# A change to a kernel

A Trainium2 kernel in raw Bass. Each change is traced through the code before it is run; then its result is given, and at the end why.

## The inputs

From the reference program:

~~~python
D_MODEL = 1024
BATCH = 1
SEQ = 256
DEPTH = 2
CHUNK = 64
Q_BLOCK = 128
NORM_EPS = 1e-6
POOL_WIDTH = D_MODEL // 4
POOL_GROUPS = 4
POOL_GROUP_DIM = POOL_WIDTH // POOL_GROUPS
POOL_WINDOWS = (2, 4, 8, 16)
CONV_WIDTH = D_MODEL // 4
CONV_K = 3
SGU_WIDTH = D_MODEL // 4
SGU_GROUPS = 4
SGU_GROUP_DIM = SGU_WIDTH // SGU_GROUPS
SGU_SEG = 128
DIFF_HEADS = 4
DIFF_QK_DIM = 64
DIFF_V_DIM = 2 * DIFF_QK_DIM
ATTN_WIDTH = DIFF_HEADS * DIFF_V_DIM
REL_BUCKETS = 32
REL_MAX_DIST = 128
N_SOFTMAX_MAPS = 2 * DIFF_HEADS
N_BRANCH = 4
D_FF = 2816
N_EXPERTS = 8
TOP_K = 2
D_FF_EXPERT = 3584
N_DENSE = (DEPTH + 1) // 2
N_MOE = DEPTH // 2
OFF_POOL = 0
OFF_CONV = OFF_POOL + POOL_WIDTH
OFF_SGU = OFF_CONV + 3 * CONV_WIDTH
OFF_ATTN = OFF_SGU + 2 * SGU_WIDTH
OFF_GATE = OFF_ATTN + 3 * ATTN_WIDTH
IN_COLS = OFF_GATE + N_BRANCH * D_MODEL
N_MEM = 256
GROUP_WIDTH = 512
D_MIX = 4 * GROUP_WIDTH
RET_HEADS = 4
RET_HEAD_DIM = 128
RET_CHUNK = 128
ROPE_BASE = 10000.0
SSD_HEADS = 8
def setup_inputs(seed=0):
    out = dict(first_inputs(seed))
    for name, value in second_inputs(seed + 1).items():
        if name != "x":
            out[name + "_2"] = value
    return out
def setup_inputs(seed=0):
    import zlib
    import numpy as np
    out = dict(_drawn_inputs(seed))
    spreads = {}
    factors = {'sgu_ln_g': 3.755,
     'k_norm_g': 2.695,
     'post_norm_g_2': 3.976,
     'conv_b_2': 3.446,
     'd_skip_2': 8.0,
     'ssd_norm_g_2': 5.257,
     'mem_norm_g_2': 8.0}
    for name, (base, spread) in spreads.items():
        noise = np.random.default_rng([zlib.crc32(name.encode()), seed]).standard_normal(out[name].shape)
        drawn = base * np.exp(spread * noise) if base else spread * noise
        out[name] = jnp.asarray(drawn.astype(out[name].dtype))
    for name, factor in factors.items():
        out[name] = (out[name] * factor).astype(out[name].dtype)
    return out
~~~

## The kernel

This version passes the check below. Parts that the changes do not touch are left out, as marked.

~~~python
import math
from contextlib import ExitStack
import numpy as np
import concourse.bass as bass
from concourse import mybir
F32 = mybir.dt.float32
U32 = mybir.dt.uint32
I32 = mybir.dt.int32
F32R = mybir.dt.float32r
ALU = mybir.AluOpType
ACT = mybir.ActivationFunctionType
AX = mybir.AxisListType
P = 128
SEQ, D = 256, 1024
TB = SEQ // P
KC = D // P
LAYERS = 2
EPS = 1e-6
WIDE = 512
NEG = -1e30
POOL_W, POOL_WINDOWS, GRP = 256, (2, 4, 8, 16), 64
HEADS, QK = 4, 64
MAPS = 2 * HEADS
BUCKETS, MAX_DIST, CHUNK = 32, 128, 64
ATTN = 512
OFF_CONV, OFF_SGU, OFF_ATTN, OFF_GATE = 256, 1024, 1536, 3072
D_FF, EXPERTS, D_EXP = 2816, 8, 3584
FF_PAIRS = [(j * WIDE, min(WIDE, D_FF - j * WIDE)) for j in range(-(-D_FF // WIDE))]
EX_PAIRS = D_EXP // WIDE
FF_CH, EX_CH = D_FF // P, D_EXP // P
REL = 384
HD = 128
TRI = SEQ + P
SSD_H, SSD_P = 8, 64
CONV2 = 4
# ... lines 36 to 42 stand in the diff
NSLOT = 5
NBANK = 8
TILE = 4096
NHIGH = 3
def common_constants():
    i = np.arange(P)
    t, s = i[:, None], i[None, :]
    parts = [t == s, t + s == P - 1, t <= s, t < s, t >= s, np.ones((P, P)), np.broadcast_to(s, (P, P))]
    return np.concatenate([np.asarray(x, np.float32) for x in parts], axis=1)
def first_constants():
    t, s = np.arange(SEQ)[:, None], np.arange(SEQ)[None, :]
    parts = []
    for w in POOL_WINDOWS:
        m = ((t <= s) & (t > s - w)) / np.minimum(s + 1, w) - (t == s)
        parts += [m[0:P], m[P:SEQ]]
    q, k = np.arange(P)[:, None] + P, np.arange(SEQ)[None, :]
    parts.append(np.where(q // CHUNK >= k // CHUNK, 0.0, NEG))
    return np.concatenate([np.asarray(x, np.float32) for x in parts], axis=1)
def bucket_columns():
    rel = np.arange(REL) - (SEQ - 1)
    nb = BUCKETS // 2
    exact = nb // 2
    n = np.abs(rel)
    nf = np.maximum(n, 1).astype(np.float32)
    large = exact + (np.log(nf / np.float32(exact)) / np.float32(math.log(MAX_DIST / exact))
                     * np.float32(nb - exact)).astype(np.int32)
    b = np.where(rel > 0, nb, 0) + np.where(n < exact, n, np.minimum(large, nb - 1))
    return (np.arange(BUCKETS)[:, None] == b[None, :]).astype(np.float32)
def second_constants():
    key = np.arange(P)[:, None]
    query = np.arange(SEQ)[None, :]
    cut = lambda f: np.concatenate([f(key, query), f(key + P, query[:, P:])], axis=1)
    parts = [cut(lambda k, q: np.where(k < q, 0.0, NEG)), cut(lambda k, q: np.where(k <= q, 0.0, NEG))]
    inv = 10000.0 ** (-np.arange(0, HD, 2, dtype=np.float32) / HD)
    ang = np.arange(SEQ, dtype=np.float32)[:, None] * inv.astype(np.float32)[None, :]
    cos, sin = np.cos(ang), np.sin(ang)
    for b in range(TB):
        parts.append(np.concatenate([cos[b * P:b * P + P]] * 2, axis=1))
    for b in range(TB):
        parts.append(np.concatenate([-sin[b * P:b * P + P], sin[b * P:b * P + P]], axis=1))
    for h in range(4):
        lg = math.log(1.0 - 2.0 ** (-5.0 - h))
        parts.append(cut(lambda k, q, lg=lg: np.where(k <= q, np.exp((q - k) * lg), 0.0) * HD ** -0.5))
    return np.concatenate([np.asarray(x, np.float32) for x in parts], axis=1)
class Ring:
    def __init__(self, n, credit=0):
        self.n, self.used, self.place, self.credit, self.next = n, [0] * n, {}, credit, 0
        self.told, self.telling = [0] * n, {}
    def lay(self, names, trips=1, kept=(), silent=(), offsets=None):
        order, held, s = [], set(), self.next
        if offsets is not None:
            order = [(s + k) % self.n for k in offsets]
        for name in names[len(order):]:
            while s in held:
                s = (s + 1) % self.n
            order.append(s)
            if name[:2] in kept or name[0] in kept:
                held.add(s)
# ... lines 101 to 103 left out
        for name, s in zip(names, order):
            assert name not in self.place, name
# ... lines 106 to 116 left out
    def before(self, name, i=None):
# ... lines 118 to 124 left out
def first_tiles(l):
    w = [("Q", l), ("K", l), ("V", l), ("UV", l), ("A", l), ("C", l), ("BR1", l)]
# ... lines 127 to 138 left out
def expert_slots():
    count = 3 * EX_PAIRS
    assert count % NSLOT == 1 and count // NSLOT == NSLOT - 1
# ... lines 142 to 204 left out
    "LM0 LM1 AR0 SQ0 SQ1 AM0 AM1 LM2 LM3 PY0 AR1 SK0 SK1 PM0 PM1 AM2 AM3 PY1 AR2 SV0 SV1 "
    "PM2 PM3 LS0 PY2 AR3 SG0 SG1 LS1 TS0 PY3 YM0 YM1 RQ0 RQ1 PS0 LS2 TS1 RK0 RK1 PS1 LS3 TS2 YD0 YD1 "
    "RV0 RV1 PS2 TS3 QR0 QR1 RG0 RG1 PS3 KR0 KR1 OY00 OY01 OY10 OY11 LR0 LR1 YS0 YS1 "
    "LR2 LR3 PR0 PR1 PR2 PR3 YR0 YR1").split()
def last_job(tile):
    kind = tile if isinstance(tile, str) else tile[0]
    if isinstance(tile, str):
        special = {"X0": "XB1", "X1": "XB3", "DT": "DT", "O0": "OY11", "O1": None, "O2": None, "O3": None}
        return special[tile] if tile in special else tile + "1"
    if kind in ("EG", "EU"):
        return tile
    if kind == "ED":
        return ("Y", tile[1], 1) if tile[2] == EX_PAIRS - 1 else None
    if kind == "FD":
        return ("FD", 1, 1) if tile[1] == len(FF_PAIRS) - 1 else None
    if kind in ("BR1", "BR2", "BR3"):
        return ("M", tile[1], int(kind[2]), 1, 1)
    return {"UV": ("SV", tile[-1]), "A": ("BG", tile[-1]), "C": ("HN", tile[-1])}.get(kind, (*tile, 1))
def closing(names):
    return {last_job(name): name for name in names if last_job(name) is not None}
def kernel_program(nc, t):
    tiles, banks = Ring(NSLOT), Ring(NBANK)
    closes = {}
    for names in (first_tiles(0), first_tiles(1), expert_tiles("m"), expert_tiles("f"), SECOND_TILES):
        closes.update(closing(names))
    for l in range(LAYERS):
        tiles.lay(first_tiles(l))
        banks.lay(first_jobs(l), silent=closes)
        if l == 0:
            banks.lay(ffn_jobs(), kept=("FD",), silent=closes)
    banks.lay([("RT",), ("RK",), ("GX0", "m", 0), ("GX0", "m", 1)])
    tiles.lay(expert_tiles("m"), EXPERTS, offsets=expert_slots())
    banks.lay(expert_jobs("m"), EXPERTS, kept=("Y",), silent=closes)
    banks.lay([("SCL", "m", b, n) for b in range(TB) for n in range(2)])
    banks.lay(norm_jobs("E"))
    tiles.lay(SECOND_TILES, LAYERS)
    banks.lay(SECOND_JOBS, LAYERS, kept=("OY",), silent=closes)
    tiles_f, banks_f = Ring(NSLOT, F_CREDIT), Ring(NBANK, F_CREDIT)
    banks_f.lay([("GX0", "f", 0), ("GX0", "f", 1)])
    tiles_f.lay(expert_tiles("f"), EXPERTS, offsets=expert_slots())
    banks_f.lay(expert_jobs("f"), EXPERTS, kept=("Y",), silent=closes)
    banks_f.lay([("SCL", "f", b, n) for b in range(TB) for n in range(2)])
    ctx = ExitStack()
    with ctx:
        def sb(name, shape, dt=F32):
            return ctx.enter_context(nc.sbuf_tensor(name, shape, dt))
        def sem(name):
            return ctx.enter_context(nc.semaphore(name))
        def placed(name, shape, dt=F32):
            at = -(-nc.sbuf_base // 32) * 32
            return sb(name, shape, dt), at
        def rounded(name, shape, at):
            return nc.alloc_sbuf_tensor_at(name, [P, *shape], F32R, offset=at)
        ring, ring_at = placed("ring", [P, NSLOT, TILE])
        h = sb("h", [P, TB, D])
        xs = sb("xs", [P, TB, D])
        xT, xT_at = placed("xT", [P, KC, SEQ])
        consts = sb("consts", [P, 7, P])
        ident, flip, le, lt, ge, ones, slots_row = (consts[:, k, :] for k in range(7))
# ... lines 264 to 269 stand in the diff
            def __init__(self, at=0):
                self.at = at
            def __call__(self, *shape):
                n = math.prod(shape)
                v = arena[:, self.at:self.at + n]
                self.at += n
                assert self.at <= ARENA, self.at
                return shaped(v, *shape)
        def shaped(v, *shape):
            if len(shape) == 1:
                return v
            names = "abcd"[:len(shape)]
            return v.rearrange(f"p ({' '.join(names)}) -> p {' '.join(names)}",
                               **{k: s for k, s in zip(names[1:], shape[1:])})
        def flat(v):
            names = "abcd"[:len(v.shape) - 1]
            return v.rearrange(f"p {' '.join(names)} -> p ({' '.join(names)})")
        def over(v, n):
            return v.unsqueeze(len(v.shape)).to_broadcast([*v.shape, n])
        def under(v, n):
            return v.unsqueeze(1).to_broadcast([v.shape[0], n, *v.shape[1:]])
        A = Views()
        pool_m = A(4, TB, SEQ)
        chunk_mask = A(SEQ)
        bias = A(MAPS, SEQ)
        pool_wd = A(LAYERS, 2, P)
        sgu_w = A(LAYERS, 4, P)
        sgu_b = A(LAYERS, 2, P)
        ln_row = A(LAYERS, 256)
        small = A(LAYERS, 32)
        lam_row = A(LAYERS, 4, QK)
        router = A(KC, EXPERTS)
        mark = A.at
        a_in = A(TB, 256)
        yaT = shaped(flat(a_in), 2, SEQ)
        poolT = A(2, SEQ)
        bgT = A(2, SEQ)
        cgT = A(2, SEQ)
        ybT = cgT
        zT = A(2, SEQ + 2)
        uT = A(2, SEQ)
        vg = A(TB, 256)
        o_sq = flat(vg)
        ycT = A(2, SEQ)
        sguT = A(4, P)
        q_n = A(TB, ATTN)
        k_n = A(TB, ATTN)
        v_t = A(TB, ATTN)
        qT = A(HEADS, SEQ)
        kT = A(HEADS, SEQ)
        o_t = q_n
        ydT = shaped(flat(k_n), HEADS, SEQ)
        lgt = A(2, 2, SEQ)
        prb = A(2, 2, SEQ)
        mixp = A(2, SEQ)
        mixT = A(2, TB, P)
        gate = A(2, TB, WIDE)
        sq_t = shaped(flat(gate), 4, ATTN)
        merged = A(TB, D)
        brev = shaped(flat(merged), MAPS, SEQ)
        rel_hot = flat(lgt)[0:BUCKETS, 0:REL]
        rel_tab = flat(lgt)[0:BUCKETS, REL:REL + MAPS]
        rel_vec = flat(lgt)[0:MAPS, 400:400 + REL]
        tiny = A(128)
        B = Views(mark)
        hidT = B(FF_CH, SEQ)
        silu = B(2, TB, WIDE)
        hid = B(2, TB, WIDE)
        E = Views()
        w_low = rounded("w_low", [NSLOT, TILE], ring_at)
        w_high = rounded("w_high", [NHIGH, TILE], arena_at + 4 * E.at)
        E(NHIGH, TILE)
        hid_high = rounded("hid_high", [EX_CH, P], arena_at + 4 * E.at)
        E(EX_CH, P)
        hid_low = rounded("hid_low", [EX_CH, P], arena_at + 4 * E.at)
        E(EX_CH, P)
        silu_e = E(2, WIDE)
        hid_e = E(2, WIDE)
        sel = E(TB, P)
        selw = E(TB, P)
        selT = E(TB, P)
        y_e = E(2, WIDE)
# ... lines 352 to 364 stand in the diff
        memT = C(KC, SEQ)
        kmT = C(4, SEQ)
        qmT = C(4, SEQ)
        vm = C(TB, 512)
        gm = C(TB, 512)
        xbc = C(8, SEQ + 4)
        xz = C(2 * TB, 512)
        xh, zs = xz[:, 0:TB, :], xz[:, TB:2 * TB, :]
        q2T = C(4, SEQ)
        k2T = C(4, SEQ)
        v2 = C(TB, 512)
        g2 = C(TB, 512)
        yT = C(16, SEQ)
# ... lines 378 to 383 stand in the diff
        rope_t = shaped(flat(xs[:, 0:1, :]), 2, 512)
        memS = shaped(flat(yT)[:, 0:TB * D], TB, D)
        cacc2 = shaped(flat(yT)[:, 2048:2048 + 4 * SEQ], 2, 2, SEQ)
        cb = [w1[:, 2, :], w1[:, 3, :]]
        sbw = shaped(flat(xbc)[:, 0:4 * TRI], 4, TRI)
        rq = shaped(flat(kmT), TB, 512)
        rk = shaped(flat(qmT), TB, 512)
        yr = shaped(flat(q2T), TB, 512)
        yo = shaped(flat(xz), TB, D)
        bank = [ctx.enter_context(nc.psum_tensor(f"bank{k}", [P, WIDE], F32)) for k in range(NBANK)]
        bias_dram = nc.dram_tensor("bias_by_distance", [MAPS, REL], F32, kind="Internal")
        tile_full = [sem(f"tile_full{k}") for k in range(NSLOT)]
        tile_free = [sem(f"tile_free{k}") for k in range(NSLOT)]
        bank_full = [sem(f"bank_full{k}") for k in range(NBANK)]
        bank_free = [sem(f"bank_free{k}") for k in range(NBANK)]
        f_tile_full = [sem(f"f_tile_full{k}") for k in range(NSLOT)]
        f_tile_free = [sem(f"f_tile_free{k}") for k in range(NSLOT)]
        f_bank_full = [sem(f"f_bank_full{k}") for k in range(NBANK)]
        f_bank_free = [sem(f"f_bank_free{k}") for k in range(NBANK)]
        x_in, common_in, first_in, zeroed = sem("x_in"), sem("common_in"), sem("first_in"), sem("zeroed")
        vec_ready, vec_out, brev_in = sem("vec_ready"), sem("vec_out"), sem("brev_in")
        norm_r, norm_x = sem("norm_r"), sem("norm_x")
        lam_dot, lam_exp, lam_done = sem("lam_dot"), sem("lam_exp"), sem("lam_done")
        qk_sq, qk_ss, qk_r, qk_n = sem("qk_sq"), sem("qk_ss"), sem("qk_r"), sem("qk_n")
        sgu_t, sgu_var, sgu_r, sgu_n = sem("sgu_t"), sem("sgu_var"), sem("sgu_r"), sem("sgu_n")
        yb_ready, yc_ready = sem("yb_ready"), sem("yc_ready")
        att_max, att_p, att_mix = sem("att_max"), sem("att_p"), sem("att_mix")
        o_sqd, o_ss, o_r, o_n = sem("o_sqd"), sem("o_ss"), sem("o_r"), sem("o_n")
        merged_up = sem("merged_up")
        rt_gap, rt_exp, rt_mask, rt_pos = sem("rt_gap"), sem("rt_exp"), sem("rt_mask"), sem("rt_pos")
        sel_ready, f_sel_ready, moe_done, f_done = sem("sel_ready"), sem("f_sel_ready"), sem("moe_done"), sem("f_done")
        flag_ready = sem("flag_ready")
        w_high_in = {"m": sem("w_high_in"), "f": sem("f_w_high_in")}
        w_low_in = {"m": sem("w_low_in"), "f": sem("f_w_low_in")}
# ... lines 418 to 423 stand in the diff
                                                               sem("dt_ln"), sem("da_ready"), sem("na_ready"))
        a_exp = sem("a_exp")
        mm_max, mm_p = sem("mm_max"), sem("mm_p")
        seg_ready, seg_exp, seg_w = sem("seg_ready"), sem("seg_exp"), sem("seg_w")
        ssd_y, ssd_sq, ssd_n = sem("ssd_y"), sem("ssd_sq"), sem("ssd_n")
        sb_abs, sb_ln, sb_sp, sb_d, sb_w = sem("sb_abs"), sem("sb_ln"), sem("sb_sp"), sem("sb_d"), sem("sb_w")
        ret_q, ret_w, ret_var, ret_r, ret_y = sem("ret_q"), sem("ret_w"), sem("ret_var"), sem("ret_r"), sem("ret_y")
        post_sq, post_done = sem("post_sq"), sem("post_done")
        dve_step, act_step, pool_step = sem("dve_step"), sem("act_step"), sem("pool_step")
        f_dve_step = sem("f_dve_step")
        out_done, tile_asked, bn_asked = sem("out_done"), sem("tile_asked"), sem("bn_asked")
        def full(job, i=None):
            if job in closes:
                return tile_used(closes[job], i)
            r, s = (banks_f, f_bank_full) if job in banks_f.place else (banks, bank_full)
            return s[r.slot(job)], r.completed(job, i)
        def tile_used(name, i=None):
            r, s = (tiles_f, f_tile_free) if name in tiles_f.place else (tiles, tile_free)
            return s[r.slot(name)], r.freed(name, i) + 1
        def drained(job, i=None):
            r, s = (banks_f, f_bank_free) if job in banks_f.place else (banks, bank_free)
            return s[r.slot(job)], r.freed(job, i) + 1
        def fr(job):
            r, s = (banks_f, f_bank_free) if job in banks_f.place else (banks, bank_free)
            return s[r.slot(job)], 1
        def out_of(job):
            r = banks_f if job in banks_f.place else banks
            return bank[r.slot(job)]
        def at(i, per, n):
            return n if i is None else i * per + n
        EX_TILES = 3 * EX_PAIRS
        EG, EU, ED = (lambda p: 2 * p), (lambda p: 2 * p + 1), (lambda k: 2 * EX_PAIRS + k)
        def high_slot(k):
            return w_high[:, k % NHIGH, :]
        def high_free(r, k, e):
            name = expert_tiles(r)[(k - NHIGH) % EX_TILES]
            ring_r, s = (tiles_f, f_tile_free) if r == "f" else (tiles, tile_free)
            slot, first, per = ring_r.place[name]
            n = first + ring_r.credit + 1 - (per if k < NHIGH else 0)
            assert n > 0
            return s[slot], n + e * per
        class Steps:
            def __init__(self, eng, s):
                self.eng, self.s, self.n, self.i, self.per = eng, s, 0, None, 0
            def link(self, ins):
                ins.then_inc(self.s, 1)
                self.n += 1
                self.eng.wait_ge(self.s, self.n if self.i is None else self.n + self.i * self.per)
            def loop(self, i, per):
                self.i, self.per, self.start = i, per, self.n
            def end(self, trips):
                assert self.n - self.start == self.per, (self.n - self.start, self.per)
                self.n, self.i = self.start + trips * self.per, None
        def tile_view(name, k, n):
            r = tiles_f if name in tiles_f.place else tiles
            return ring[:, r.slot(name), 0:k * n].rearrange("p (k n) -> p k n", n=n)
        def halves(src, k):
            v = src.rearrange("(k p) n -> p k n", p=P)
            return [(0, k // 2, v[:, 0:k // 2, :]), (k // 2, k, v[:, k // 2:k, :])]
        def sources(name, e=None):
            kind, w_in = name[0], t["w_in"]
            if kind in ("Q", "K", "V", "UV", "A", "C", "G"):
                l = name[1]
                off = {"Q": OFF_ATTN, "K": OFF_ATTN + ATTN, "V": OFF_ATTN + 2 * ATTN, "UV": OFF_SGU, "A": 0,
                       "C": OFF_CONV + 256}.get(kind)
# ... lines 489 to 524 left out
        def _(sp):
# ... lines 526 to 538 left out
            for l in range(LAYERS):
# ... lines 540 to 552 left out
            with sp.Fori(0, LAYERS) as l:
                for name in SECOND_TILES:
                    load(name, sources2(name, l), l)
            sp.wait_ge(h_new, LAYERS + 1)
# ... lines 557 to 559 left out
        def _(pe):
# ... lines 561 to 628 left out
            def mixer(l):
# ... lines 630 to 682 left out
                w = tile(("C", l), KC, WIDE)
# ... lines 684 to 856 left out
            mask = rt[:, 122:138]
# ... lines 858 to 872 left out
            norm_turn(("E",), xs, lambda b: (norm_x, 8 + b + 1))
            with pe.Fori(0, LAYERS) as l:
# ... lines 875 to 1036 left out
                    pe.wait_ge(ret_q, at(l, 4, b + 1))
                    turn(f"QR{b}", [rq[:, b, k * P:(k + 1) * P] for k in range(4)], l)
                by_rows("RG", ["RG0", "RG1"])
                head_apply("PS3", sbw[:, 1, :], v2, 3, (sb_w, at(l, 4, 4)))
                for b in range(TB):
                    pe.wait_ge(ret_q, at(l, 4, 2 + b + 1))
                    turn(f"KR{b}", [rk[:, b, k * P:(k + 1) * P] for k in range(4)], l)
                pe.wait_ge(*drained("YD1", l))
                out_tile(1, first=True)
                pe.wait_ge(*drained("KR1", l))
                pe.wait_ge(*drained("QR1", l))
                causal("LR0", k2T[:, 0, :], q2T[:, 0, :])
                causal("LR1", k2T[:, 1, :], q2T[:, 1, :])
                branch_turn("YS", g2, drained("PS3", l))
                pe.wait_ge(*drained("YM1", l))
                out_tile(3)
                causal("LR2", k2T[:, 2, :], q2T[:, 2, :])
                causal("LR3", k2T[:, 3, :], q2T[:, 3, :])
                pe.wait_ge(*drained("RV1", l))
                for hd in range(4):
                    head_apply(f"PR{hd}", w1[:, hd, :], vm, hd, drained(f"LR{hd}", l))
                pe.wait_ge(*drained("YS1", l))
                out_tile(2)
                branch_turn("YR", yr, (ret_y, l + 1))
                pe.wait_ge(*drained("YR1", l))
                out_tile(0, last=True)
        @block.gpsimd
        def _(pool):
            early = [(rel_hot, t["bucket_columns"]), (rel_tab, t["rel_bias"]),
                     (arena[:, 0:2304], t["first_constants"])]
            for l in range(LAYERS):
                early.append((small[:, l, 3:5], t["pool_scale"][l].rearrange("(c p) -> p c", p=P)))
                early.append((sgu_w[:, l], t["sgu_w"][l].rearrange("g p q -> p g q")))
                for a in range(2):
                    early.append((sgu_b[a * GRP:(a + 1) * GRP, l],
                                  t["sgu_b"][l].rearrange("(c a) p -> a c p", a=2)[a].partition_broadcast(GRP)))
                early.append((small[:, l, 5:11].rearrange("p (k c) -> p k c", c=2),
                              t["conv_w"][l].rearrange("k (c p) -> p k c", p=P)))
            early.append((ln_row, t["sgu_ln_g"].partition_broadcast(P)))
            early.append((lam_row, t["diff_lambda"].partition_broadcast(P)))
            for a in range(2):
                early.append((small[a * QK:(a + 1) * QK, :, 0], t["q_norm_g"].rearrange("l d -> d l")))
                early.append((small[a * QK:(a + 1) * QK, :, 1], t["k_norm_g"].rearrange("l d -> d l")))
            early.append((small[:, :, 2], t["subln_g"].rearrange("l d -> d l")))
            early.append((router, t["router_w"][0].rearrange("(c p) e -> p c e", p=P)))
            pool.memset(pool_wd, 0.0).then_inc(pool_step, 1)
            with nc.allow_non_contiguous_dma(reason="small parameters, features on partitions"):
                for dst, src in early:
                    pool.dma_start(dst, src).then_inc(first_in, 16)
                pool.wait_ge(pool_step, 1)
                for l in range(LAYERS):
                    for a in range(2):
                        src = t["pool_w"][l].rearrange("(g a) c d -> a c g d", a=2)[a]
                        pool.dma_start(pool_wd[a * GRP:(a + 1) * GRP, l, :, a * GRP:(a + 1) * GRP],
                                       src).then_inc(first_in, 16)
            assert len(early) + 2 * LAYERS == FIRST_LOADS, len(early) + 2 * LAYERS
            pool.wait_ge(*drained(("VEC",)))
            pool.dma_start(bias_dram.ap(), rel_vec).then_inc(vec_out, 16)
# ... lines 1095 to 1103 stand in the diff
                             (par_all[:, l, 16:48].rearrange("p (k c) -> p k c", c=8),
                              t["conv_w_2"][l].rearrange("k (c p) -> p k c", p=P)),
                             (par_all[:, l, 48:56], t["conv_b_2"][l].rearrange("(c p) -> p c", p=P)),
                             (par_all[:, l, 56:64], t["dt_bias_2"][l].partition_broadcast(P)),
                             (par_all[:, l, 64:72], t["a_log_2"][l].partition_broadcast(P)),
                             (par_all[:, l, 72:80], t["d_skip_2"][l].partition_broadcast(P))]
# ... lines 1110 to 1115 stand in the diff
                pool.dma_start(ssd_row, t["ssd_norm_g_2"][l].partition_broadcast(P)).then_inc(rows_in, 16)
        @block.scalar
        def _(act):
            steps = Steps(act, act_step)
            act.dma_start(h[:], t["x"][0].rearrange("(b p) d -> p b d", p=P)).then_inc(x_in, 16)
            act.dma_start(consts[:].rearrange("p a b -> p (a b)"), t["common_constants"]).then_inc(common_in, 16)
            with nc.allow_non_contiguous_dma(reason="gains, features on partitions"):
                act.dma_start(gains[:, 0:2, :], t["norm1_g"].rearrange("l (c p) -> p l c", p=P)).then_inc(common_in, 16)
                act.dma_start(gains[:, 2:4, :], t["norm2_g"].rearrange("l (c p) -> p l c", p=P)).then_inc(common_in, 16)
            def inv_root(out, ss, n, signal=None, count=1):
                steps.link(act.activation(out, ss, ACT.Ln, scale=1.0 / n, bias=EPS))
                ins = act.activation(out, out, ACT.Exp, scale=-0.5)
                if signal is None:
                    steps.link(ins)
                else:
                    ins.then_inc(signal, count)
            def norm(ready, src=h, together=False):
                if together:
                    act.wait_ge(*ready(0))
                    for b in range(TB):
                        ins = act.activation(xs[:, b, :], src[:, b, :], ACT.Square, accum_out=ssq[:, b:b + 1])
                    steps.link(ins)
                    inv_root(rstd[:, 0:TB], ssq[:, 0:TB], D, norm_r, TB)
                    return
                for b in range(TB):
                    act.wait_ge(*ready(b))
                    steps.link(act.activation(xs[:, b, :], src[:, b, :], ACT.Square, accum_out=ssq[:, b:b + 1]))
                    inv_root(rstd[:, b:b + 1], ssq[:, b:b + 1], D, norm_r)
            def copy_out(dst, job, i=None, scale=1.0, func=ACT.Copy, n=None):
                act.wait_ge(*full(job, i))
                o = out_of(job)
                src = shaped(o[:, 0:n or WIDE], *dst.shape[1:]) if len(dst.shape) > 2 else o[:, 0:n or WIDE]
                act.activation(dst, src, func, scale=scale).then_inc(*fr(job))
            def attention(kind, l, u):
                if kind == "L":
                    qb, _ = UNITS[u]
                    nk = (qb + 1) * P
                    act.wait_ge(att_max, at(l, 8, u + 1))
                    if u >= 2:
                        act.wait_ge(att_mix, at(l, 8, u - 1))
                    for m in range(2):
                        ins = act.activation(prb[:, u % 2, m, 0:nk], lgt[:, u % 2, m, 0:nk], ACT.Exp,
                                             bias=tiny[:, 64 + 2 * u + m:65 + 2 * u + m],
                                             accum_out=tiny[:, 80 + 2 * u + m:81 + 2 * u + m])
                        if m == 1:
                            ins.then_inc(att_p, 1)
                elif kind == "AT":
                    qb, _ = UNITS[u]
                    act.wait_ge(*full(("AT", l, u)))
                    n = (qb + 1) * P
                    act.activation(flat(mixT[:, u % 2])[:, 0:n], out_of(("AT", l, u))[:, 0:n],
                                   ACT.Copy).then_inc(*fr(("AT", l, u)))
                elif kind == "PV":
                    qb, hd = UNITS[u]
                    act.wait_ge(*full(("PV", l, u)))
                    act.activation(o_t[:, qb, hd * P:(hd + 1) * P], out_of(("PV", l, u))[:, 0:P],
                                   ACT.Copy).then_inc(*fr(("PV", l, u)))
                    if hd == HEADS - 1:
# ... lines 1174 to 1285 left out
            act.activation(rt[:, 66:68], rt[:, 64:66], ACT.Exp).then_inc(rt_exp, 1)
# ... lines 1287 to 1292 left out
            act.wait_ge(h_new, 1)
            act.dma_start(memS, t["mem_2"][0].rearrange("(b p) d -> p b d", p=P)).then_inc(mem_in, 16)
            norm(lambda b: (mem_in, 16), memS, together=True)
            with act.Fori(0, LAYERS) as l:
# ... lines 1297 to 1326 left out
                norm(lambda b: (h_new, l + 1), together=True)
# ... lines 1328 to 1414 left out
            steps.end(LAYERS)
        @block.vector
        def _(dve):
            steps = Steps(dve, dve_step)
            link = steps.link
            def norm(tag, n0, gain, src=h, i=None, first=lambda b: None):
# ... lines 1421 to 1424 left out
                for b in range(TB):
                    for hf in range(2):
# ... lines 1427 to 1429 left out
                        dst = (memT if tag == ("E",) else xT)[:, 4 * hf:4 * hf + 4, b * P:(b + 1) * P]
# ... lines 1431 to 1596 left out
            def route():
                row8 = slots_row[:, 0:8]
                dve.wait_ge(*full(("RT",)))
                dve.tensor_copy(rt[:, 0:16], out_of(("RT",))[:, 0:16]).then_inc(*fr(("RT",)))
                dve.wait_ge(*drained(("RT",)))
                for b in range(TB):
                    link(dve.max(rt[:, 16 + 8 * b:24 + 8 * b], rt[:, 8 * b:8 * b + 8]))
                for b in range(TB):
                    link(dve.max_index(rt[:, 32 + 8 * b:40 + 8 * b].bitcast(U32), rt[:, 16 + 8 * b:24 + 8 * b],
                                       rt[:, 8 * b:8 * b + 8]))
                link(dve.tensor_copy(rt[:, 48:64], rt[:, 32:48].bitcast(U32)))
                top = shaped(rt[:, 16:32], TB, 8)
                dve.tensor_tensor(rt[:, 64:66], top[:, :, 1], top[:, :, 0], ALU.subtract).then_inc(rt_gap, 1)
                for b in range(TB):
                    for k in range(2):
                        a = 72 + 16 * k + 8 * b
                        link(dve.tensor_scalar(rt[:, a:a + 8], row8, rt[:, 48 + 8 * b + k:49 + 8 * b + k], None,
                                               ALU.is_equal))
                dve.tensor_tensor(rt[:, 122:138], rt[:, 72:88], rt[:, 88:104], ALU.add).then_inc(rt_mask, 1)
                dve.wait_ge(rt_exp, 1)
                link(dve.tensor_scalar(rt[:, 68:70], rt[:, 66:68], 1.0, None, ALU.add))
                link(dve.reciprocal(rt[:, 68:70], rt[:, 68:70]))
                link(dve.tensor_tensor(rt[:, 70:72], rt[:, 68:70], rt[:, 66:68], ALU.mult))
                link(dve.memset(rt[:, 104:122], 0.0))
                link(dve.memset(rt[:, 138:156], -1.0))
                comb = shaped(rt[:, 104:122], TB, 9)
                pos = shaped(rt[:, 138:156], TB, 9)
                for b in range(TB):
                    link(dve.tensor_scalar(comb[:, b, 0:8], rt[:, 72 + 8 * b:80 + 8 * b], rt[:, 68 + b:69 + b], None,
                                           ALU.mult))
                    link(dve.scalar_tensor_tensor(out=comb[:, b, 0:8], in0=rt[:, 88 + 8 * b:96 + 8 * b],
                                                  scalar=rt[:, 70 + b:71 + b], in1=comb[:, b, 0:8], op0=ALU.mult,
# ... lines 1629 to 1631 left out
                mask = shaped(rt[:, 122:138], TB, 8)
# ... lines 1633 to 1635 left out
                link(dve.tensor_reduce(rt[:, 164:165], o[:, 16:24], AX.X, ALU.max))
                dve.sem_inc(*fr(("RK",)))
                link(dve.tensor_scalar(rt[:, 200:201].bitcast(I32), rt[:, 164:165], float(CAPACITY), None, ALU.is_gt))
# ... lines 1639 to 1641 left out
            def choose(e, offset, signal):
                comb = shaped(rt[:, 104:122], TB, 9)
                pos = shaped(rt[:, 138:156], TB, 9)
                one = rt[:, 165:167].unsqueeze(2)
                two = rt[:, 167:169].unsqueeze(2)
                link(dve.tensor_copy(one, pos[:, :, bass.ts(e, 1)]))
                link(dve.tensor_copy(two, comb[:, :, bass.ts(e, 1)]))
                if offset:
                    link(dve.tensor_scalar(rt[:, 165:167], rt[:, 165:167], float(offset), None, ALU.subtract))
                for b in range(TB):
                    link(dve.tensor_scalar(sel[:, b, :], slots_row, rt[:, 165 + b:166 + b], None, ALU.is_equal))
                for b in range(TB):
                    ins = dve.tensor_scalar(selw[:, b, :], sel[:, b, :], rt[:, 167 + b:168 + b], None, ALU.mult)
# ... lines 1655 to 1740 left out
            dve.sem_inc(h_new, 1)
            dve.wait_ge(mem_in, 16)
            norm(("E",), lambda b: 8 + b + 1, None, memS)
            dve.wait_ge(second_in, 16 * SECOND_LOADS)
            with dve.Fori(0, LAYERS) as l:
# ... lines 1746 to 1822 left out
                def stick_out(hd):
                    g = g2[:, :, hd * P:(hd + 1) * P]
                    dve.wait_ge(*drained("SG1", l))
                    dve.wait_ge(*full(f"PS{hd}", l))
                    dve.tensor_tensor(g, shaped(out_of(f"PS{hd}")[:, 0:SEQ], TB, P), g, ALU.mult).then_inc(*fr(f"PS{hd}"))
                def rotate(job, dst, b):
                    dve.wait_ge(*full(job, l))
                    o = shaped(out_of(job)[:, :], 4, P)
                    ra, rb = shaped(rope_t[:, 0, :], 4, P), shaped(rope_t[:, 1, :], 4, P)
                    dve.tensor_tensor(ra, o, under(rope_c[:, b, :], 4), ALU.mult)
                    dve.tensor_tensor(rb[:, :, 0:64], o[:, :, 64:P], under(rope_s[:, b, 0:64], 4), ALU.mult)
                    link(dve.tensor_tensor(rb[:, :, 64:P], o[:, :, 0:64], under(rope_s[:, b, 64:P], 4), ALU.mult))
                    dve.sem_inc(*fr(job))
                    link(dve.tensor_tensor(shaped(dst[:, b, :], 4, P), ra, rb, ALU.add))
                    dve.sem_inc(ret_q, 1)
                link(dve.tensor_copy(par[:, 0:80], par_all[:, bass.ts(l, 1), :].rearrange("p a b -> p (a b)")))
                dve.tensor_tensor(mgT[:, :, :], memT, over(par[:, 8:16], SEQ), ALU.mult).then_inc(mg_ready, 1)
                for b in range(TB):
                    dve.wait_ge(norm_r, 10 + 2 * l + b + 1)
                    dve.tensor_scalar(xs[:, b, :], h[:, b, :], rstd[:, b:b + 1], None, ALU.mult).then_inc(norm_x, 1)
                for b in range(TB):
                    for hf in range(2):
                        job = f"P{b}{hf}"
                        dve.wait_ge(*full(job, l))
                        dve.tensor_tensor(xT[:, 4 * hf:4 * hf + 4, b * P:(b + 1) * P], shaped(out_of(job)[:, :], 4, P),
                                          over(par[:, 4 * hf:4 * hf + 4], P), ALU.mult).then_inc(*fr(job))
                link(dve.memset(xbc[:, :, 0:3], 0.0))
                for c in range(8):
                    if c % 2 == 0:
                        dve.wait_ge(*drained(f"XB{c // 2}", l))
                    if c >= 4:
                        dve.wait_ge(conv_y, at(l, 4, c // 2 - 1))
                    acc = cacc2[:, (c // 2) % 2, c % 2, :]
                    link(dve.tensor_scalar(acc, xbc[:, c, 0:SEQ], par[:, 16 + c:17 + c], None, ALU.mult))
                    for k in range(1, CONV2):
                        ins = dve.scalar_tensor_tensor(out=acc, in0=xbc[:, c, k:k + SEQ],
                                                       scalar=par[:, 16 + 8 * k + c:17 + 8 * k + c], in1=acc,
                                                       op0=ALU.mult, op1=ALU.add)
                        if k < CONV2 - 1:
                            link(ins)
                        else:
                            ins.then_inc(conv_acc, 1)
                dve.wait_ge(*full("DT", l))
                link(dve.tensor_tensor(shaped(s2[:, 0:16], TB, 8), shaped(out_of("DT")[:, 0:16], TB, 8),
                                       under(par[:, 56:64], TB), ALU.add))
                dve.sem_inc(*fr("DT"))
                dve.scalar_tensor_tensor(out=s2[:, 16:32], in0=s2[:, 0:16], scalar=-1.0, in1=s2[:, 0:16], op0=ALU.mult,
                                         op1=ALU.max).then_inc(dt_abs, 1)
                dve.wait_ge(dt_ln, l + 1)
                link(dve.scalar_tensor_tensor(out=s2[:, 32:48], in0=s2[:, 0:16], scalar=0.0, in1=s2[:, 16:32],
                                              op0=ALU.max, op1=ALU.add))
                dve.wait_ge(a_exp, l + 1)
                for b in range(TB):
                    ins = dve.scalar_tensor_tensor(out=s2[:, 48 + 8 * b:56 + 8 * b], in0=s2[:, 32 + 8 * b:40 + 8 * b],
                                                   scalar=-1.0, in1=par[:, 80:88], op0=ALU.mult, op1=ALU.mult)
                ins.then_inc(da_ready, 1)
                dve.wait_ge(*full("AC", l))
                link(dve.tensor_scalar(s2[:, 64:80], out_of("AC")[:, 0:16], -1.0, None, ALU.mult))
# ... lines 1881 to 1886 stand in the diff
                segment_maps(0)
                mem_max(2)
                mem_max(3)
                ssd_out(0)
                segments(1)
                mem_probs(2)
                mem_probs(3)
                segment_maps(1)
                mem_out(0)
                mem_out(1)
                ssd_out(1)
                segments(2)
                segment_maps(2)
                mem_out(2)
                mem_out(3)
                stick_logits(0)
                ssd_out(2)
                segments(3)
                stick_softplus(0)
                segment_maps(3)
                stick_logits(1)
                stick_less(0)
                stick_softplus(1)
                ssd_out(3)
                rotate("RQ0", rq, 0)
                rotate("RQ1", rq, 1)
                stick_out(0)
                stick_logits(2)
                stick_less(1)
                stick_softplus(2)
                dve.wait_ge(ssd_sq, l + 1)
                dve.wait_ge(rows_in, 32 * l + 32)
                for b in range(TB):
                    z = shaped(zs[:, b, :], 2, 256)
                    link(dve.tensor_tensor(z, z, over(s2[:, 180 + 2 * b:182 + 2 * b], 256), ALU.mult))
                link(dve.tensor_tensor(zs[:, :, :], zs[:, :, :], under(ssd_row, TB), ALU.mult))
                dve.sem_inc(ssd_n, 1)
                rotate("RK0", rk, 0)
                rotate("RK1", rk, 1)
                stick_out(1)
                stick_logits(3)
                stick_less(2)
                stick_softplus(3)
                stick_out(2)
                stick_less(3)
                stick_out(3)
                for hd in range(4):
                    dve.wait_ge(*full(f"LR{hd}", l))
                    dve.tensor_tensor(w1[:, hd, :], out_of(f"LR{hd}")[:, 0:TRI], decay[:, hd, :],
                                      ALU.mult).then_inc(*fr(f"LR{hd}"))
                for hd in range(4):
                    dve.wait_ge(*full(f"PR{hd}", l))
                    o = out_of(f"PR{hd}")
                    for b in range(TB):
                        k = 4 * b + hd
                        ins = dve.bn_stats(s2[:, 104 + 6 * k:110 + 6 * k], o[:, b * P:(b + 1) * P])
                    link(ins)
                dve.sem_inc(bn_asked, 1)
# ... lines 1945 to 1970 left out
                dve.sem_inc(h_new, 1)
            steps.end(LAYERS)
# ... lines 1973 to 1984 left out
CONSTANTS = {"common_constants": common_constants, "first_constants": first_constants,
             "bucket_columns": bucket_columns, "second_constants": second_constants}
def kernel(**inputs):
# ... lines 1988 to 1991 left out
    for name, shape in INPUTS.items():
        arrays[name] = np.ascontiguousarray(inputs[name])
        assert arrays[name].shape == shape and arrays[name].dtype == np.float32, name
# ... lines 1995 to 2002 left out
~~~

## The check

Each version is built for the chip and then run in the instruction-level simulator with its race detector on. The run must end, and the outputs must be finite and agree with the reference within bounds. A version can fail by a data race, a semaphore race, a deadlock, NaN or inf, wrong values, a read of memory that it has not written, or a refusal by the build. The simulator fills memory that was never written with NaN and refuses most reads of bytes that still belong to an earlier tile.

## Change 1, to the kernel above

~~~diff
--- before.py
+++ after.py
@@ -36,7 +36,7 @@
 OFF2 = {"RQ": 0, "RK": 512, "RV": 1024, "RG": 1536, "X0": 2048, "X1": 2560, "Z": 3072, "DT": 3584,
         "SQ": 3592, "SK": 4104, "SV": 4616, "SG": 5128, "MQ": 5640, "MG": 6152}
 FIRST_LOADS = 25
-SECOND_LOADS = 15
+SECOND_LOADS = 14
 CAPACITY = 128
 DVE_E, DVE_2, ACT_2 = 4, 66, 21
 F_CREDIT = 6
@@ -264,6 +264,7 @@
         gains = sb("gains", [P, 4, KC])
         ssq = sb("ssq", [P, 8])
         rstd = sb("rstd", [P, 8])
+        par_all = sb("par_all", [P, LAYERS, 80])
         ARENA = 25400
         arena, arena_at = placed("arena", [P, ARENA])
         class Views:
@@ -352,13 +353,12 @@
         xg_low = rounded("xg_low", [KC, P], arena_at + 4 * E.at)
         xg = E(KC, P)
         xg_high = rounded("xg_high", [KC, P], xT_at)
-        rt = E(256)
+        rt = Views(ARENA - 256)(256)
         flag_word = rt[0:1, 200:201].bitcast(I32)
         C = Views()
         mask_strict, mask_incl = C(TRI), C(TRI)
         rope_c, rope_s = C(TB, P), C(TB, P)
         decay = C(4, TRI)
-        par_all = C(LAYERS, 80)
         par = C(96)
         post_row = C(D)
         ssd_row = C(512)
@@ -378,6 +378,7 @@
         w1 = C(4, TRI)
         tmpd = C(TB, P)
         small2 = C(256)
+        assert max(C.at, E.at) <= ARENA - 256
         mgT = xT
         pm = shaped(flat(xs[:, 0:1, :]), 2, 2, SEQ)
         pmT = shaped(flat(xs[:, 1:2, :]), 2, 4, P)
@@ -418,6 +419,7 @@
         hid_high_in = {"m": sem("hid_high_in"), "f": sem("f_hid_high_in")}
         xg_high_in = {"m": sem("xg_high_in"), "f": sem("f_xg_high_in")}
         xg_low_in = {"m": sem("xg_low_in"), "f": sem("f_xg_low_in")}
+        maps_in = sem("maps_in")
         second_in, mem_in, rows_in, h_new, mg_ready = (sem("second_in"), sem("mem_in"), sem("rows_in"), sem("h_new"),
                                                        sem("mg_ready"))
         conv_acc, conv_y, dt_abs, dt_ln, da_ready, na_ready = (sem("conv_acc"), sem("conv_y"), sem("dt_abs"),
@@ -1095,9 +1097,8 @@
             pool.wait_ge(vec_out, 16)
             pool.dma_start(brev, bass.AP(bias_dram, 0, [[1, P], [REL, MAPS], [1, SEQ]])).then_inc(brev_in, 16)
             pool.wait_ge(brev_in, 16)
-            pool.wait_ge(h_new, 1)
-            late = [(arena[:, 0:2816], t["second_constants"])]
             with nc.allow_non_contiguous_dma(reason="small parameters, features on partitions"):
+                late = []
                 for l in range(LAYERS):
                     late += [(par_all[:, l, 0:8], t["pre_norm_g_2"][l].rearrange("(c p) -> p c", p=P)),
                              (par_all[:, l, 8:16], t["mem_norm_g_2"][l].rearrange("(c p) -> p c", p=P)),
@@ -1110,6 +1111,8 @@
                 for dst, src in late:
                     pool.dma_start(dst, src).then_inc(second_in, 16)
             assert len(late) == SECOND_LOADS
+            pool.wait_ge(h_new, 1)
+            pool.dma_start(arena[:, 0:2816], t["second_constants"]).then_inc(maps_in, 16)
             with pool.Fori(0, LAYERS) as l:
                 pool.wait_ge(h_new, l + 1)
                 pool.dma_start(post_row, t["post_norm_g_2"][l].partition_broadcast(P)).then_inc(rows_in, 16)
@@ -1881,6 +1884,7 @@
                 dve.sem_inc(*fr("AC"))
                 mem_max(0)
                 mem_max(1)
+                dve.wait_ge(maps_in, 16)
                 segments(0)
                 mem_probs(0)
                 mem_probs(1)
~~~

### Trace

1. The hunks in order:
   - `SECOND_LOADS` goes from 15 to 14.
   - `par_all` becomes its own SBUF tensor [128, 2, 80].
   - `rt` moves to the last 256 words of the arena, and the arena view `par_all` is removed, so every later C view shifts down 160 words.
   - An assert bounds `C.at` and `E.at`.
   - A semaphore `maps_in` is added.
   - On gpsimd, the parameter loads move ahead of `pool.wait_ge(h_new, 1)`, and the constants load moves after it with `maps_in`.
   - On vector, `dve.wait_ge(maps_in, 16)` is added before `segments(0)`.

2. Count of loads. The list per layer is pre_norm, mem_norm, conv_w, conv_b, dt_bias, a_log and d_skip: seven, so 14 for two layers. `assert len(late) == SECOND_LOADS` holds. `second_in` reaches 14*16 = 224, which is what vector waits for before its loop.

3. Does SBUF still hold everything? In bytes per partition: ring 81920, `h` 8192, `xs` 8192, `xT` 8192, `consts` 3584, `gains` 128, `ssq` and `rstd` 64, arena 101600, `par_all` 640. The sum is 212512. The Trainium skill's SBUF page gives 224 KiB minus 16 KiB of scratch, 212992. That leaves a few hundred bytes. The new 640 is a multiple of 32, so it adds no padding before `arena`. Small constants placed by the builder do not show; on the printed allocations it fits, narrowly.

4. Arena extents.
   - E: 12288 + 3584 + 3584 + 1024 + 1024 + 3*256 + 1024 + 1024 = 24320.
   - C: maps 768 + 512 + 1536 = 2816, `par` to 2912, `post_row` to 3936, `ssd_row` to 4448, `memT` to 6496, four blocks of 1024 to 10592, `xbc` to 12672, `xz` to 14720, four blocks to 18816, `yT` to 22912, `w1` to 24448, `tmpd` to 24704, `small2` to 24960.
   - A ends with `tiny` at 24580; B ends at 17280.
   - `rt` is 25144 to 25400. The new assert holds, as does the one in `Views`, at exactly 25400.

5. Does `rt` now read bytes that older views once filled? The printed reads have writers: 0:16 by the copy, 16:32 by `dve.max`, 32:48 by `max_index`, 48:64 by the cast, 64:66 by the subtract, 66:68 by scalar's `Exp`, 68:70 by the add and the reciprocal, 70:72 by the mult, 72:104 by `is_equal`, 104:122 and 138:156 by memset, 122:138 by add, 164 by the reduce, 200 by the compare. 165:169 is filled in `choose` before use. Columns 156:164 have no printed access. No overlap with A, E or C remains, so the move removes aliases and adds none.

6. May the parameter loads run early? Their destination is no longer arena memory; `par_all` has no earlier reader or writer. Its printed reader is `dve.tensor_copy(par[:, 0:80], par_all[...])`, behind `second_in` at 224. All fourteen increments are needed to reach 224, so the wait cannot pass on partial completions. This closes.

7. Is the maps load ordered after the expert views? It overwrites arena words 0:2816, under `w_high`. `pool.wait_ge(h_new, 1)` still stands directly before it. `post_row` and `ssd_row` start at 2912, outside its range. Its row is contiguous, so leaving the non-contiguous guard is harmless.

8. Who reads the maps before `maps_in`? Vector formerly had them through `second_in`. In trip l=0 the printed work before the new wait uses `par`, `xbc`, `s2`, `h`, `xT`, `memT`: no mask, rope or decay. `rotate` (rope), `stick_logits` and the `decay[:, hd, :]` products all come after `segments(0)` on vector. `mem_max(0)` and `mem_max(1)` precede the wait; their bodies are left out, and they belong to the memory attention. In trip l=1 the wait is met at 16 already, and nothing reloads the maps. Scalar and tensor reads of the maps, if any, are on lines left out.

9. Could `maps_in` deadlock? Directly before this load gpsimd waits for `h_new` 1, which vector increments before its loop. The load then completes without vector, and the row loads for l=0 follow on the same queue. No cycle appears.

10. Do the shifted C views open a new overlap? `par` at 2816 abuts the maps without sharing a word. `par` and `memT` are written by vector after its own `dve.sem_inc(h_new, 1)`, and `memS` is loaded after scalar waits for `h_new` 1. The 160-word shift leaves these orders intact.

11. Weighing. The riskiest access is the first masked read in `segments(0)`, closed by `dve.wait_ge(maps_in, 16)`. The remaining doubts are the few hundred bytes of SBUF slack and unprinted readers on other engines. The forecast is that the version passes.

Verdict before the run: it passes the check (chance of passing: 86 in 100).

### Result

The version passed the check.

## Why change 1 passed

A near version failed with a data race:

~~~text
RaceCondition: Single-core race (core 0)
WRITE(arena) without proper synchronization with prior op READ(arena) which is SP_sequencer instruction #1049, but this WRITE is only synchronized with SP_sequencer instructions through #1046.
Prior Instruction I-506 :  SP TensorLoad wait:S[flag_ready]>=1 out=[R[SP_tmp_load_arena_505]] in=[dt.int32@arena_set+24520:[[25400, 1], [1, 1]]] 
Current Instruction I-7963 : DVE Memset out=[dt.float32@arena_set+24448:[[25400, 128], [1, 256]]] mode=Const constant=0  update:S[dve_step]++1
~~~

From that version to this one:

~~~diff
--- before.py
+++ after.py
@@ -354,5 +354,5 @@
         xg = E(KC, P)
         xg_high = rounded("xg_high", [KC, P], xT_at)
-        rt = E(256)
+        rt = Views(ARENA - 256)(256)
         flag_word = rt[0:1, 200:201].bitcast(I32)
         C = Views()
@@ -379,4 +379,5 @@
         tmpd = C(TB, P)
         small2 = C(256)
+        assert max(C.at, E.at) <= ARENA - 256
         mgT = xT
         pm = shaped(flat(xs[:, 0:1, :]), 2, 2, SEQ)
~~~

The place that could most easily break is `flag_word`, the word of `rt` that SP reads. In the near version `rt = E(256)` starts at 24320, so `flag_word` is at 24520, the address in I-506. Removing `par_all` from C moves `tmpd` from 24608 down to 24448. The DVE Memset I-7963 writes 256 words from 24448, exactly `tmpd`, and so covers that word. It is ordered only after SP instructions through #1046, while the read is #1049: nothing orders the write after it.

`rt = Views(ARENA - 256)(256)` puts `rt` at 25144 to 25400 and the flag at 25344. C ends at 24960 and E at 24320, and `assert max(C.at, E.at) <= ARENA - 256` keeps them apart.

In the kernel before the change, `rt` ended at 24576 and `tmpd` began at 24608, so this memset missed the flag. There `w1` (23072 to 24608) covered it instead; its writes likely came after better ordering, but some of them are not printed.

The deciding rule comes from the message: a write over a word that another engine reads must be synchronized through that read. The addresses come from the code. The maps are also ordered: `dve.wait_ge(maps_in, 16)` precedes the printed uses on vector.

On a chip. No chip run of this version is shown, and a pass in the simulator leaves that open.

The trace in hindsight. The forecast was right. Step 5 decided it, with the sums of step 4: `rt` at 25144 lies above C and E, "so the move removes aliases and adds none". The trace did not follow SP's read of `flag_word`: step 4 lists `tmpd` from 24448 to 24704 but does not set it against that word, and step 11 named the maps read as the riskiest access instead. The recounts agree: C.at 24960, E.at 24320, `tiny` to 24580, and 212512 bytes with a few hundred left. Step 8 rested on left-out lines for `mem_max` and for readers on other engines; the pass settles that doubt and the SBUF slack for this build and simulator run.

To carry over. When a view is removed from a shared arena, recompute the addresses of all later views, and check each word that another engine reads late, such as a flag loaded by SP, against the new writers and their ordering.
